# Rework of the chunk prologue: per-tile input loads, rotary angles and positions moved one chunk ahead, transposed-input evacuation moved to VectorE, and retimed early conv taps, weight splits and score bias

A Trainium2 kernel in raw Bass, reviewed for correctness before it was run.

## The reference

~~~python
import math
import jax, jax.numpy as jnp
from jax import lax
import numpy as np
D_MODEL = 1024
BATCH = 1
SEQ = 2048
DEPTH = 1
CHUNK = 64
PLE_DIM = 256
CONV_DIM = 512
CONV_WIDTH = 31
N_HEADS = 8
N_KV_HEADS = 2
HEAD_DIM = 64
ATTN_DIM = N_HEADS * HEAD_DIM
KV_DIM = N_KV_HEADS * HEAD_DIM
GROUP = N_HEADS // N_KV_HEADS
WINDOW = 128
WINDOW_CHUNKS = WINDOW // CHUNK
ROPE_THETA = 10000.0
D_FF = 2816
FFN_CONV_WIDTH = 3
N_BRANCHES = 2
EPS = 1e-6
IN_DIM = 2 * CONV_DIM + ATTN_DIM + 2 * KV_DIM + N_BRANCHES * D_MODEL
kernel_name = "hybrid_conformer_swa_sink_gated_block"
def rms_norm(x, g):
    xf = x.astype(jnp.float32)
    y = xf * lax.rsqrt(jnp.mean(xf * xf, axis=-1, keepdims=True) + EPS)
    return (y * g.astype(jnp.float32)).astype(x.dtype)
def layer_norm(x, g, b):
    xf = x.astype(jnp.float32)
    mu = jnp.mean(xf, axis=-1, keepdims=True)
    var = jnp.mean(jnp.square(xf - mu), axis=-1, keepdims=True)
    y = (xf - mu) * lax.rsqrt(var + EPS)
    return (y * g.astype(jnp.float32) + b.astype(jnp.float32)).astype(x.dtype)
def causal_depthwise_conv(x, w, b):
    K, C = w.shape
    y = lax.conv_general_dilated(
        x, w[:, None, :].astype(x.dtype), window_strides=(1,), padding=[(K - 1, 0)],
        dimension_numbers=('NWC', 'WIO', 'NWC'), feature_group_count=C)
    return y + b.astype(x.dtype)
def apply_rope(t, positions):
    half = HEAD_DIM // 2
    inv_freq = ROPE_THETA ** (-jnp.arange(half, dtype=jnp.float32) / half)
    ang = positions.astype(jnp.float32)[..., None] * inv_freq
    cos = jnp.cos(ang)[:, :, None, :]
    sin = jnp.sin(ang)[:, :, None, :]
    tf = t.astype(jnp.float32)
    t1, t2 = tf[..., :half], tf[..., half:]
    return jnp.concatenate([t1 * cos - t2 * sin, t2 * cos + t1 * sin], axis=-1).astype(t.dtype)
def sliding_window_sink_attention(q, k, v, sinks):
    B, S = q.shape[0], q.shape[1]
    nc = S // CHUNK
    qc = q.reshape(B, nc, CHUNK, N_KV_HEADS, GROUP, HEAD_DIM)
    kc = k.reshape(B, nc, CHUNK, N_KV_HEADS, HEAD_DIM)
    vc = v.reshape(B, nc, CHUNK, N_KV_HEADS, HEAD_DIM)
    def band(t):
        pad = jnp.zeros_like(t[:, :WINDOW_CHUNKS - 1])
        tp = jnp.concatenate([pad, t], axis=1)
        return jnp.concatenate([tp[:, j:j + nc] for j in range(WINDOW_CHUNKS)], axis=2)
    kb, vb = band(kc), band(vc)
    scale = HEAD_DIM ** -0.5
    scores = jnp.einsum('bnqhgd,bnkhd->bnhgqk', qc, kb,
                        preferred_element_type=jnp.float32) * scale
    key_chunk = (jnp.arange(nc)[:, None] - (WINDOW_CHUNKS - 1)
                 + jnp.arange(WINDOW)[None, :] // CHUNK)
    valid = (key_chunk >= 0)[None, :, None, None, None, :]
    scores = jnp.where(valid, scores, -jnp.inf)
    sink = sinks.astype(jnp.float32).reshape(1, 1, N_KV_HEADS, GROUP, 1, 1)
    m = jnp.maximum(jnp.max(scores, axis=-1, keepdims=True), sink)
    pr = jnp.exp(scores - m)
    denom = jnp.sum(pr, axis=-1, keepdims=True) + jnp.exp(sink - m)
    pr = (pr / denom).astype(v.dtype)
    out = jnp.einsum('bnhgqk,bnkhd->bnqhgd', pr, vb)
    return out.reshape(B, S, ATTN_DIM)
def _normal(k, shape, scale):
    return jax.random.normal(k, shape, jnp.float32) * scale
def setup_inputs(seed: int = 0) -> dict:
    key = jax.random.key(seed)
    ks = jax.random.split(key, 24)
    L, D = DEPTH, D_MODEL
    gain = lambda k, n: 1.0 + _normal(k, (L, n), 0.05)
    return {
        "x": _normal(ks[0], (BATCH, SEQ, D), 1.0),
        "p": _normal(ks[1], (DEPTH, BATCH, SEQ, PLE_DIM), 1.0),
        "positions": (jnp.arange(SEQ, dtype=jnp.int32)[None, :]
                      + jax.random.randint(ks[2], (BATCH, 1), 0, 1024, dtype=jnp.int32)),
        "g_pre_mix": gain(ks[3], D),
        "w_in": _normal(ks[4], (L, D, IN_DIM), D ** -0.5),
        "conv_dw_w": _normal(ks[5], (L, CONV_WIDTH, CONV_DIM), CONV_WIDTH ** -0.5),
        "conv_dw_b": _normal(ks[6], (L, CONV_DIM), 0.02),
        "conv_ln_g": gain(ks[7], CONV_DIM),
        "conv_ln_b": _normal(ks[8], (L, CONV_DIM), 0.02),
        "w_conv_out": _normal(ks[9], (L, CONV_DIM, D), CONV_DIM ** -0.5),
        "attn_sinks": _normal(ks[10], (L, N_HEADS), 1.0),
        "w_attn_out": _normal(ks[11], (L, ATTN_DIM, D), ATTN_DIM ** -0.5),
        "w_out": _normal(ks[12], (L, D, D), D ** -0.5),
        "g_post_mix": gain(ks[13], D),
        "g_pre_ffn": gain(ks[14], D),
        "w_up": _normal(ks[15], (L, D, 2 * D_FF), D ** -0.5),
        "ffn_dw_w": _normal(ks[16], (L, FFN_CONV_WIDTH, D_FF), FFN_CONV_WIDTH ** -0.5),
        "ffn_dw_b": _normal(ks[17], (L, D_FF), 0.02),
        "w_down": _normal(ks[18], (L, D_FF, D), D_FF ** -0.5),
        "g_post_ffn": gain(ks[19], D),
        "w_ple": _normal(ks[20], (L, PLE_DIM, D), PLE_DIM ** -0.5),
        "w_ple_gate": _normal(ks[21], (L, D, D), D ** -0.5),
    }
def reference(x, p, positions, g_pre_mix, w_in, conv_dw_w, conv_dw_b, conv_ln_g, conv_ln_b,
              w_conv_out, attn_sinks, w_attn_out, w_out, g_post_mix, g_pre_ffn, w_up,
              ffn_dw_w, ffn_dw_b, w_down, g_post_ffn, w_ple, w_ple_gate):
    B, S, D = x.shape
    h = x
    split_at = [2 * CONV_DIM, 2 * CONV_DIM + ATTN_DIM, 2 * CONV_DIM + ATTN_DIM + KV_DIM,
                2 * CONV_DIM + ATTN_DIM + 2 * KV_DIM]
    for i in range(DEPTH):
        u = rms_norm(h, g_pre_mix[i])
        z = u @ w_in[i]
        z_glu, q, k, v, z_gate = jnp.split(z, split_at, axis=-1)
        a, b = jnp.split(z_glu, 2, axis=-1)
        c = a * jax.nn.sigmoid(b)
        c = causal_depthwise_conv(c, conv_dw_w[i], conv_dw_b[i])
        c = jax.nn.silu(layer_norm(c, conv_ln_g[i], conv_ln_b[i]))
        y_conv = c @ w_conv_out[i]
        q = apply_rope(q.reshape(B, S, N_HEADS, HEAD_DIM), positions)
        k = apply_rope(k.reshape(B, S, N_KV_HEADS, HEAD_DIM), positions)
        v = v.reshape(B, S, N_KV_HEADS, HEAD_DIM)
        y_attn = sliding_window_sink_attention(q, k, v, attn_sinks[i]) @ w_attn_out[i]
        gates = jax.nn.sigmoid(z_gate).reshape(B, S, N_BRANCHES, D)
        y = gates[:, :, 0, :] * y_conv + gates[:, :, 1, :] * y_attn
        h = h + rms_norm(y @ w_out[i], g_post_mix[i])
        u = rms_norm(h, g_pre_ffn[i])
        gate, val = jnp.split(u @ w_up[i], 2, axis=-1)
        gate = causal_depthwise_conv(gate, ffn_dw_w[i], ffn_dw_b[i])
        f = (jax.nn.gelu(gate, approximate=True) * val) @ w_down[i]
        h = h + rms_norm(f, g_post_ffn[i])
        h = h + (p[i] @ w_ple[i]) * jax.nn.sigmoid(h @ w_ple_gate[i])
    return h
_drawn_inputs = setup_inputs
def setup_inputs(seed=0):
    import zlib
    import numpy as np
    out = dict(_drawn_inputs(seed))
    spreads = {}
    factors = {'conv_ln_b': 3.695, 'attn_sinks': 8.0, 'ffn_dw_b': 5.066}
    for name, (base, spread) in spreads.items():
        noise = np.random.default_rng([zlib.crc32(name.encode()), seed]).standard_normal(out[name].shape)
        drawn = base * np.exp(spread * noise) if base else spread * noise
        out[name] = __import__('jax').numpy.asarray(drawn.astype(out[name].dtype))
    for name, factor in factors.items():
        out[name] = (out[name] * factor).astype(out[name].dtype)
    return out
~~~

## The kernel before

This version passed the check below.

Parts that the change does not touch are left out, as marked.

~~~python
from contextlib import ExitStack
import numpy as np
import concourse.bass as bass
from concourse import mybir
F32 = mybir.dt.float32
F32R = mybir.dt.float32r
I32 = mybir.dt.int32
ALU = mybir.AluOpType
ACT = mybir.ActivationFunctionType
AX = mybir.AxisListType
ds = bass.ds
P = 128
D = 1024
SEQ = 2048
T = 512
CHUNKS = SEQ // T
TT = T // P
KD_ = D // P
CONV = 512
NC = CONV // P
TAPS = 31
HALO = TAPS - 1
EARLY = 15
LATE = TAPS - EARLY
TAPS_A, TAPS_B = 6, 10
HEADS = 8
HD = 64
PAIRS = HEADS // 2
CH = 64
SUB = T // CH
FF = 2816
NF = FF // P
F1 = 16
F2 = NF - F1
PLE = 256
NP = PLE // P
EPS = 1e-6
SCALE = HD ** -0.5
SLOTS = 2
B_GLU = 0
B_QKV = B_GLU + 2 * NC
B_GA = B_QKV + PAIRS + 2
B_MRG = B_GA + KD_
B_WO = B_MRG + 2 * KD_
# ... lines 45 to 48 left out
B_WP = B_DN2 + F2 * KD_ // 8
B_PG = B_WP + NP * KD_ // 8
NB = B_PG + KD_
assert NB == 122 and all(b % 2 == 0 for b in (B_QKV, B_GA, B_MRG, B_WO, B_UP1, B_DN1, B_UP2, B_DN2, B_WP, B_PG, NB))
COLS = {}
# ... lines 54 to 59 left out
NCOL = sum(w for _, w in COLS.values())
N_X, N_LN, N_POST, N_PRE, N_PF = range(5)
NORMS = 5
Q_LN, Q_POST, Q_PRE, Q_PF = 0, NC, NC + KD_, NC + 2 * KD_
NQ = NC + 3 * KD_
TWO_PI = 2 * np.pi
# ... lines 66 to 68 left out
MAGIC = 1.5 * 2 ** 23
PI_IN = 3.1415925
def build_kernel(nc, x, p, positions, weights, columns, identity, out):
    with ExitStack() as ctx:
        top = [(nc.sbuf_base + 63) // 64 * 64]
        def region(nbytes):
# ... lines 75 to 77 left out
            return at
        def sb(name, shape, dt, at=None):
            n = 4 * int(np.prod(shape[1:]))
            return nc.alloc_sbuf_tensor_at(name, shape, dt, offset=region(n) if at is None else at)
        K = 1024
# ... lines 83 to 106 left out
        k_dup = sb("k_dup", [P, 2, CH + T], F32)
        v_odd = sb("v_odd", [P, TT, P], F32)
        v_even = sb("v_even", [P, TT + 1, P], F32)
        at = region(22 * K)
        junk = sb("junk", [P, D], F32, at + 8 * K)
        u_tmp = sb("u_tmp", [P, 2, T], F32, at + 4 * K)
        qT = sb("qT", [P, PAIRS, T], F32, at)
        cos_t = sb("cos_t", [P, T], F32, at + 8 * K)
        sin_t = sb("sin_t", [P, T], F32, at + 10 * K)
        pos_i = sb("pos_i", [P, T], I32, at + 12 * K)
        angle = sb("angle", [P, T], F32, at + 14 * K)
        turns = sb("turns", [P, T], F32, at + 16 * K)
        trig = sb("trig", [P, 2, T], F32, at + 18 * K)
        glu_sg = sb("glu_sg", [P, 2, T], F32, at + 12 * K)
        rope_a = sb("rope_a", [P, 2, T], F32, at + 12 * K)
        rope_b = sb("rope_b", [P, 2, T], F32, at + 16 * K)
        prob = sb("prob", [P, 2, PAIRS, P], F32, at + 8 * K)
        probT = sb("probT", [P, 2, PAIRS, P], F32, at + 12 * K)
        v_cur = sb("v_cur", [P, 2, 2, 2, HD], F32, at + 16 * K)
# ... lines 126 to 130 left out
        y_tmp = sb("y_tmp", [P, 2, T], F32, at + 12 * K)
        h_tmp = sb("h_tmp", [P, 2, T], F32, at + 12 * K)
        g_in = sb("g_in", [P, 2, 2 + T], F32, at)
        g_conv = sb("g_conv", [P, 2, T], F32, at + 4 * K + 64)
        g_act = sb("g_act", [P, 2, T], F32, at + 8 * K + 64)
        f_val = sb("f_val", [P, 2, T], F32, at + 12 * K + 64)
        f_tmp = sb("f_tmp", [P, 2, T], F32, at + 16 * K + 64)
        ple_sg = sb("ple_sg", [P, 2, T], F32, at)
        ple_t = sb("ple_t", [P, 2, T], F32, at + 4 * K)
        ssum = sb("ssum", [P, T], F32)
        sq = sb("sq", [P, 2, T], F32)
        diag = sb("diag", [P, TT, P], F32)
        r_ffn = sb("r_ffn", [P, T], F32)
        ident = sb("ident", [P, P], F32)
        ones = sb("ones", [P, P], F32)
        col = sb("col", [P, NCOL], F32)
        prev_bias = sb("prev_bias", [P, CH], F32)
        x_ss = sb("x_ss", [P, TT], F32)
        n_root = sb("n_root", [P, TT], F32)
# ... lines 150 to 159 left out
        ps = ctx.enter_context(nc.psum_tensor("ps", [P, 8, T], F32))
        SMALL, BC = 6, 7
        XT_BANK = 2
        QK_BANK = 2, 3, 0, 1, 4
        V_BANK = 5
        GA_BANK = 2
        SC = 0
        PV = 6
        GB_BANK, CV_BANK, AT_BANK = (0, 2), (1, 3), (4, 5)
        WO_BANK = 0, 2, 6, 7, 1, 3, 4, 5
        DN1_BANK = 4
        DN2_BANK = 4, 5, 0, 1
        PLE_BANK = 2, 3, 4, 5, 0, 1, 2, 3
        PG_BANK = 4, 5, 0, 1, 2, 3, 4, 5
        OT_BANK = 6, 7, 0, 1
# ... lines 175 to 182 left out
        def sem(name):
            return ctx.enter_context(nc.semaphore(name))
# ... lines 185 to 214 left out
        h3_step, h3_mid, h3_hi, h3_lo, ple_sig, ple_mul, out_ready, ot_done, os_out = map(
            sem, ("h3_step", "h3_mid", "h3_hi", "h3_lo", "ple_sig", "ple_mul", "out_ready", "ot_done", "os_out"))
        SETUPS = 7
        block = ctx.enter_context(nc.Block())
        @block.sync
        def _(sp):
            sp.dma_start(col[:, :], columns).then_inc(const_loaded, 16)
            sp.dma_start(ident[:, :], identity).then_inc(const_loaded, 16)
            def load_x(token):
                sp.dma_start(x_rows[:, :, :], x[ds(token, T), :].rearrange("(t p) d -> p t d", p=P)).then_inc(x_loaded, 16)
                sp.dma_start(pos_i[:, :], positions[0:1, ds(token, T)].broadcast_to([P, T])).then_inc(pos_loaded, 16)
            load_x(0)
            with sp.Fori(0, CHUNKS) as c:
                def load_blocks(first, count):
                    with sp.Fori(0, count // 2) as i:
                        for par in range(2):
                            sp.wait_ge(w_lo_ready, c * NB + 2 * i + (first + par + 1))
                            sp.dma_start(w_stage[:, par].rearrange("p k n -> p (k n)"),
                                         weights[2 * i + (first + par)]).then_inc(w_loaded[par], 16)
                load_blocks(0, B_UP1)
                sp.wait_ge(c_lo, c * NC + NC)
                sp.dma_start(p_rows[:, :, :], p[ds(c * T, T), :].rearrange("(t p) d -> p t d", p=P)).then_inc(p_loaded, 16)
                load_blocks(B_UP1, NB - B_UP1)
                load_x(((c + 1) & (CHUNKS - 1)) * T)
        @block.gpsimd
        def _(pool):
            pool.sem_inc(w_lo_ready, SLOTS)
            with pool.Fori(0, CHUNKS * NB // 2) as i:
                for par in range(2):
                    pool.wait_ge(w_hi_ready, 2 * i + (par + 1))
                    nc.gpsimd.tensor_tensor(w_lo[:, par], w_stage[:, par], w_hi[:, par].bitcast(F32),
                                            ALU.subtract).then_inc(w_lo_ready, 1)
        @block.scalar
        def _(act):
            copy = nc.scalar.activation
            act.sem_inc(out_stored, 16 * KD_)
            act.sem_inc(gate_a_ready, 2)
            act.sem_inc(y2_out, 4)
            act.sem_inc(d1_out, 2)
            act.sem_inc(ple_sig, 2)
            act.sem_inc(os_out, 4)
            act.wait_ge(const_loaded, 32)
            act.wait_ge(setup, SETUPS)
            def x_square(c, t):
                if t == 0:
                    act.wait_ge(x_loaded, c * 16 + 16)
                copy(junk[:, :], x_rows[:, t], ACT.Square, accum_out=x_ss[:, t:t + 1]).then_inc(x_squared, 1)
                act.wait_ge(x_squared, c * TT + t + 1)
            def root(src, count):
                copy(n_root[:, :], src, ACT.Sqrt, bias=column("eps"), scale=1.0 / count).then_inc(root_ready, 1)
            for t in range(TT):
                x_square(0, t)
            root(x_ss[:, :], D)
            with act.Fori(0, CHUNKS) as c:
                def split(half, par):
                    act.wait_ge(block_done, c * NB + 2 * half + (par + 1))
                    act.wait_ge(w_loaded[par], (c * (NB // 2) + half + 1) * 16)
                    copy(w_hi[:, par], w_stage[:, par], ACT.Copy).then_inc(w_hi_ready, 1)
                def split_block(b):
                    split(b // 2, b % 2)
                def done(b):
                    act.wait_ge(block_done, c * NB + b + (1 + SLOTS))
                def square(q, src, slot):
                    act.wait_ge(ss_added, c * NQ + q + 1)
                    copy(sq[:, slot], src, ACT.Square).then_inc(sq_ready, 1)
                split(0, 0)
                split(0, 1)
                with act.Fori(0, 2) as i:
                    for n in range(4):
                        act.wait_ge(xt_done, c * KD_ + 4 * i + (n + 1))
                        copy(h[:, 4 * i + n], ps[:, XT_BANK + n], ACT.Copy).then_inc(h_loaded, 1)
                def u_tiles(i):
                    for n in range(2):
                        act.wait_ge(ut_ready, c * KD_ + 2 * i + (n + 1))
                        copy(u_hi[:, 2 * i + n], u_tmp[:, n], ACT.Copy).then_inc(u_hi_ready, 1)
                with act.Fori(0, 2) as i:
                    u_tiles(i)
                split(B_GLU // 2 + 1, 0)
                u_tiles(2)
                split(B_GLU // 2 + 1, 1)
                u_tiles(3)
                act.wait_ge(trig_ready, c * 2 + 1)
                copy(sin_t[:, :], trig[:, 0], ACT.Sin, scale=column("sin_sign")).then_inc(trig_done, 1)
                act.wait_ge(trig_ready, c * 2 + 2)
                copy(cos_t[:, :], trig[:, 1], ACT.Sin).then_inc(trig_done, 1)
                act.wait_ge(out_stored, c * (16 * KD_) + 16 * KD_)
                split(B_GLU // 2 + 2, 0)
                split(B_GLU // 2 + 2, 1)
                for j in range(NC):
                    if j >= 2:
                        split(B_GLU // 2 + j + 1, 0)
                    done(B_GLU + max(2 * j + 1, 3))
                    act.wait_ge(glu_done, c * NC + j + 1)
                    copy(glu_sg[:, j % 2], ps[:, 2 * j + 1], ACT.Sigmoid).then_inc(glu_sig, 1)
                    if j >= 2:
                        split(B_GLU // 2 + j + 1, 1)
                for j in range(PAIRS + 1):
# ... lines 312 to 321 left out
                def attend_q(i):
                    for s in range(2):
                        now = ds(2 * CH * i + CH * s, CH)
                        copy(q_diag[0:CH, s, :, 0:CH], qT[0:CH, :, now], ACT.Copy)
                        copy(q_diag[CH:P, s, :, CH:P], qT[CH:P, :, now], ACT.Copy).then_inc(q_diag_ready, 1)
                act.wait_ge(rope_done, (c + 1) * (PAIRS + 1))
                act.wait_ge(q_zeroed, c + 1)
# ... lines 329 to 332 left out
                copy(v_even[CH:P, 0], v_even[CH:P, TT], ACT.Copy)
                copy(v_odd[:, :, :], v_new, ACT.Copy).then_inc(v_step, 1)
                act.wait_ge(v_step, c + 1)
                copy(v_even[0:CH, 0:TT], v_new[0:CH], ACT.Copy)
                copy(v_even[CH:P, 1:TT + 1], v_new[CH:P], ACT.Copy).then_inc(v_ready, 1)
                def attend_exp(i):
                    for s in range(2):
                        act.wait_ge(sm_ready, c * SUB + 2 * i + (s + 1))
                        for a in range(PAIRS):
                            copy(prob[:, s, a], ps[:, SC + s, P * a:P * a + P], ACT.Exp, bias=s_neg[:, s, a:a + 1],
                                 scale=SCALE, accum_out=s_den[:, s, a:a + 1])
                        copy(s_sinke[:, s], s_sink[:, s], ACT.Exp).then_inc(exp_done, 1)
                def attend(i, more):
# ... lines 346 to 354 left out
                    for s in range(2):
                        act.wait_ge(t_done, c * SUB + 2 * i + (s + 1))
                        copy(probT[:, s], four(ps[:, PV + s]), ACT.Copy).then_inc(pt_ready, 1)
                    for s in range(2):
                        copy(gate_a[:, 2 * i + s], ps[:, GA_BANK + s], ACT.Sigmoid).then_inc(gate_a_ready, 1)
                    for s in range(2):
                        act.wait_ge(pv_done, c * SUB + 2 * i + (s + 1))
                        now = ds(2 * CH * i + CH * s, CH)
                        ao = four(ps[:, PV + s])
                        copy(ca_hi[0:CH, NC:, now], ao[0:CH, :, 0:CH], ACT.Copy)
                        copy(ca_hi[CH:P, NC:, now], ao[CH:P, :, CH:P], ACT.Copy).then_inc(ao_hi, 1)
                    if more:
                        attend_exp(i + 1)
# ... lines 368 to 385 left out
                gate_b_tile(0, 1)
                act.wait_ge(ssum_done, c * (NORMS - 1) + 1)
                root(ps[:, SMALL, 0:TT], CONV)
                split_block(B_MRG + 4)
                for j in range(NC):
# ... lines 391 to 394 left out
                    act.wait_ge(silu_ready, c * NC + j + 1)
                    copy(ca_hi[:, j], silu_c[:, j % 2], ACT.Copy).then_inc(c_hi, 1)
                    if j == 1:
                        split_block(B_MRG + 5)
                def merge_y(i):
                    for n in range(2):
                        act.wait_ge(yt_ready, c * KD_ + 2 * i + (n + 1))
                        copy(y_hi[:, 2 * i + n], y_tmp[:, n], ACT.Copy).then_inc(y_hi_ready, 1)
                split_block(B_MRG + 6)
                merge_y(0)
# ... lines 405 to 417 left out
                def out_projection(j):
                    done(B_WO + max(j, 3))
                    square(Q_POST + j, ps[:, WO_BANK[j]], j % 2)
                    copy(acc[:, j], ps[:, WO_BANK[j]], ACT.Copy).then_inc(y2_out, 1)
                for b in range(2, 6):
                    split_block(B_WO + b)
# ... lines 424 to 435 left out
                split_block(B_UP1 + 1)
                act.wait_ge(ssum_done, c * (NORMS - 1) + 2)
                root(ps[:, SMALL, 0:TT], D)
                def mid_tiles(i):
# ... lines 440 to 454 left out
                act.wait_ge(bc_ready, c * NORMS + N_PRE + 1)
                copy(r_ffn[:, :], ps[:, BC], ACT.Copy).then_inc(r_ffn_ready, 1)
                split_block(B_UP1 + 5)
                def up(i, n, first_block, first_tile, splits=True):
# ... lines 459 to 468 left out
                    act.wait_ge(ft_ready, item)
                    copy(f_hi[:, 2 * i + (first_tile % F1 + n)], f_tmp[:, n], ACT.Copy).then_inc(f_hi_ready, 1)
                up(0, 0, B_UP1, 0, splits=False)
                split_block(B_UP1 + 6)
# ... lines 473 to 479 left out
                with act.Fori(0, KD_ // 2) as i:
                    for n in range(2):
                        split(B_DN1 // 2 + 2 * i + (n + 1), 0)
                        split(B_DN1 // 2 + 2 * i + (n + 1), 1)
                        copy(acc[:, 2 * i + n], ps[:, DN1_BANK + n], ACT.Copy).then_inc(d1_out, 1)
                for k in range(NP):
                    act.wait_ge(pt_done, c * NP + k + 1)
                    copy(f_hi[:, F1 - NP + k], ps[:, PV + k], ACT.Copy).then_inc(p_hi, 1)
                with act.Fori(0, F2 // 2) as i:
                    for n in range(2):
                        up(i, n, B_UP2, F1)
                nxt = B_DN2
                for j in range(KD_):
# ... lines 493 to 496 left out
                    square(Q_PF + j, acc[:, j], j % 2)
                act.wait_ge(ssum_done, c * (NORMS - 1) + 4)
                root(ps[:, SMALL, 0:TT], D)
                for j in range(6):
                    if j == 0:
                        split(B_WP // 2 + 1, 0)
                    done(B_WP + j // 4)
                    copy(ple[:, j], ps[:, PLE_BANK[j]], ACT.Copy).then_inc(ple_out, 1)
                def h3_tiles(i):
                    for n in range(2):
                        act.wait_ge(h3_mid, c * KD_ + 2 * i + (n + 1))
                        copy(y_hi[:, 2 * i + n], h[:, 2 * i + n], ACT.Copy).then_inc(h3_hi, 1)
                h3_tiles(0)
                split(B_PG // 2, 1)
# ... lines 511 to 515 left out
                for j in range(6, KD_):
                    copy(ple[:, j], ps[:, PLE_BANK[j]], ACT.Copy).then_inc(ple_out, 1)
                def ple_gate(j):
                    done(B_PG + max(j, 3))
                    act.wait_ge(out_ready, c * KD_ + j + 1)
                    copy(ple_sg[:, j % 2], ps[:, PG_BANK[j]], ACT.Sigmoid).then_inc(ple_sig, 1)
                def out_rows(f):
                    act.wait_ge(ot_done, c * KD_ + f + 1)
                    copy(ple[:, f], ps[:, OT_BANK[f % 4]], ACT.Copy).then_inc(os_out, 1)
                    act.wait_ge(os_out, c * KD_ + f + 5)
                    act.dma_start(out[ds(c * T, T), P * f:P * f + P].rearrange("(t p) d -> p t d", p=P),
# ... lines 527 to 551 left out
                out_rows(7)
            act.wait_ge(out_stored, (CHUNKS + 1) * 16 * KD_)
        @block.tensor
        def _(pe):
# ... lines 556 to 558 left out
            with pe.Fori(0, CHUNKS) as c:
                def ready(b):
                    pe.wait_ge(w_lo_ready, c * NB + b + (1 + SLOTS))
                def product(bank, par, kk, hi, lo, start, stop):
                    nc.tensor.matmul(bank, w_hi[:, par, kk], hi, start=start, stop=False)
                    nc.tensor.matmul(bank, w_hi[:, par, kk], lo, start=False, stop=False)
                    return nc.tensor.matmul(bank, w_lo[:, par, kk], hi, start=False, stop=stop)
                def full_block(b, par, bank, hi, lo, between=None):
                    ready(b)
                    for k in range(8):
# ... lines 569 to 588 left out
                    pe.wait_ge(ss_added, c * NQ + (q_end + 2))
                    for t in range(TT):
                        last = nc.tensor.matmul(ps[:, SMALL, t:t + 1], ssum[:, P * t:P * t + P], ones[:, 0:1],
                                                start=True, stop=True)
                    last.then_inc(ssum_done, 1)
                def spread(n):
                    pe.wait_ge(diag_ready, c * NORMS + (n + 1))
                    nc.tensor.matmul(ps[:, BC], ones[:, :], diag[:, :, :].rearrange("p t n -> p (t n)"),
                                     start=True, stop=True).then_inc(bc_ready, 1)
                pe.wait_ge(x_loaded, c * 16 + 16)
                pe.wait_ge(ple_sig, c * KD_ + 2)
                for f in range(KD_):
                    if f >= 4:
                        pe.wait_ge(h_loaded, c * KD_ + f - 3)
                    for t in range(TT):
                        last = nc.tensor.transpose(ps[:, XT_BANK + f % 4, P * t:P * t + P], x_rows[:, t, P * f:P * f + P], ident[:, :])
                    last.then_inc(xt_done, 1)
                pe.wait_ge(os_out, c * KD_ + 4)
                spread(N_X)
                pe.wait_ge(h_loaded, c * KD_ + KD_)
                four_by_tile(B_GLU, (0, 1, 2, 3), u_hi, u_lo, u_hi_ready, u_ready)
                for b in range(4, 8):
# ... lines 611 to 624 left out
                def scores(i):
                    for s in range(2):
                        pe.wait_ge(q_diag_ready, c * SUB + 2 * i + (s + 1))
                        for a in range(PAIRS):
                            lhs = q_diag[:, s, a]
# ... lines 630 to 639 left out
                def attend(i, more):
# ... lines 641 to 646 left out
                    for s in range(2):
                        pe.wait_ge(pn_ready, c * SUB + 2 * i + (s + 1))
                        pe.wait_ge(ao_lo, c * SUB + 2 * i + (s + 1))
                        for a in range(PAIRS):
                            last = nc.tensor.transpose(ps[:, PV + s, P * a:P * a + P], prob[:, s, a], ident[:, :])
# ... lines 652 to 654 left out
                    for s in range(2):
                        pe.wait_ge(pt_ready, c * SUB + 2 * i + (s + 1))
                        pe.wait_ge(v_cur_ready, c * SUB + 2 * i + (s + 1))
                        for a in range(PAIRS):
                            last = nc.tensor.matmul(ps[:, PV + s, P * a:P * a + P],
# ... lines 660 to 682 left out
                def conv_mean():
                    pe.wait_ge(ao_lo, c * SUB + (SUB + 2))
                    pe.wait_ge(ln_summed, c * (NC - 1) + NC - 1)
                    nc.tensor.matmul(ps[:, BC], ones[:, :], ssum[:, :], start=True, stop=True).then_inc(mean_ready, 1)
# ... lines 687 to 803 left out
        def _(dve):
            V = nc.vector
# ... lines 806 to 815 left out
            dve.wait_ge(setup, SETUPS)
            def norm(c, n, src, count):
                at = (c * NORMS + n) * 6
                dve.wait_ge(root_ready, c * NORMS + (n + 1))
                V.tensor_scalar(n_var[:, :], src, 1.0 / count, EPS, ALU.mult, ALU.add).then_inc(norm_step, 1)
                V.reciprocal(n_r[:, :], n_root[:, :]).then_inc(norm_step, 1)
# ... lines 822 to 830 left out
                V.tensor_tensor(diag[:, :, :], ident[:, :].unsqueeze(1).broadcast_to([P, TT, P]),
                                n_r[:, :].unsqueeze(2).broadcast_to([P, TT, P]), ALU.mult).then_inc(diag_ready, 1)
            def angles(c):
                dve.wait_ge(pos_loaded, c * 16 + 16)
                step = [0]
                def trig_link(ins):
                    step[0] += 1
                    ins.then_inc(trig_step, 1)
                    dve.wait_ge(trig_step, c * 14 + step[0])
                trig_link(V.tensor_copy(angle[:, :], pos_i[:, :]))
                trig_link(V.tensor_scalar(angle[:, :], angle[:, :], column("inv_freq"), None, ALU.mult))
                for s in range(2):
                    r = trig[:, s]
                    trig_link(V.tensor_scalar(turns[:, :], angle[:, :], float(1 / TWO_PI), 0.25 * s, ALU.mult, ALU.add))
                    trig_link(V.tensor_scalar(turns[:, :], turns[:, :], MAGIC, -MAGIC, ALU.add, ALU.add))
                    trig_link(V.scalar_tensor_tensor(r, turns[:, :], -C1, angle[:, :], ALU.mult, ALU.add))
                    trig_link(V.scalar_tensor_tensor(r, turns[:, :], -C2, r, ALU.mult, ALU.add))
                    trig_link(V.scalar_tensor_tensor(r, turns[:, :], -C3, r, ALU.mult, ALU.add))
                    trig_link(V.tensor_scalar(r, r, s * np.pi / 2, PI_IN, ALU.add, ALU.min))
                    V.tensor_scalar(r, r, -PI_IN, None, ALU.max).then_inc(trig_ready, 1)
                assert step[0] == 14
            norm(0, N_X, x_ss[:, :], D)
            with dve.Fori(0, CHUNKS) as c:
                def done(b):
                    dve.wait_ge(block_done, c * NB + b + (1 + SLOTS))
                def zero_sum(which):
                    V.memset(ssum[:, :], 0.0).then_inc(ss_zeroed, 1)
                def add_square(q, slot, which):
                    dve.wait_ge(ss_zeroed, c * 4 + (which + 1))
                    dve.wait_ge(sq_ready, c * NQ + q + 1)
                    dve.wait_ge(ss_added, c * NQ + q + 2)
                    V.tensor_tensor(ssum[:, :], ssum[:, :], sq[:, slot], ALU.add).then_inc(ss_added, 1)
                dve.wait_ge(bc_ready, c * NORMS + N_X + 1)
                for j in range(KD_ + 1):
                    if j < KD_:
                        dve.wait_ge(h_loaded, c * KD_ + j + 1)
                        if j >= 2:
                            dve.wait_ge(u_ready, c * KD_ + j - 1)
                        V.scalar_tensor_tensor(u_tmp[:, j % 2], h[:, j], column("g_pre_mix", j), ps[:, BC],
                                               ALU.mult, ALU.mult).then_inc(ut_ready, 1)
                    if j >= 1:
                        dve.wait_ge(u_hi_ready, c * KD_ + j)
                        V.tensor_tensor(u_lo[:, j - 1], u_tmp[:, (j - 1) % 2], u_hi[:, j - 1].bitcast(F32),
                                        ALU.subtract).then_inc(u_ready, 1)
                angles(c)
                def tap(j, t, count, beside):
                    src = conv_in[:, j, ds(t, T)]
                    dst = conv_acc[:, j]
                    if isinstance(t, int) and t == 0:
                        V.tensor_scalar(dst, src, column("conv_w", j * TAPS), column("conv_b", j),
                                        ALU.mult, ALU.add).then_inc(conv_tap, 1)
                    else:
                        dve.wait_ge(conv_tap, c * (NC * TAPS) + (count - beside + 1))
                        V.scalar_tensor_tensor(dst, src, column("conv_w", t + j * TAPS), dst, ALU.mult,
                                               ALU.add).then_inc(conv_tap, 1)
                def early_taps(pair, first, end):
                    for t in range(first, end):
                        for n in range(2):
# ... lines 889 to 896 left out
                dve.wait_ge(halo_in, c + 1)
                glu(0)
                early_taps(0, 0, EARLY)
                glu(1)
                V.tensor_copy(conv_halo[:, :, :], conv_in[:, :, T:])
                dve.wait_ge(trig_done, c * 2 + 2)
                V.tensor_copy(k_dup[:, :, 0:CH], k_dup[:, :, T:T + CH]).then_inc(k_halo, 1)
                dve.wait_ge(k_halo, c + 1)
                for j in range(PAIRS + 1):
                    early_taps(1, EARLY * j // (PAIRS + 1), EARLY * (j + 1) // (PAIRS + 1))
                    if j == PAIRS:
                        V.memset(q_diag[:, :, :, :], 0.0).then_inc(q_zeroed, 1)
                    at = (c * (PAIRS + 1) + j) * 2
                    done(B_QKV + j)
                    dve.wait_ge(rope_swapped, c * (PAIRS + 1) + j + 1)
                    V.tensor_tensor(rope_a[:, j % 2], ps[:, QK_BANK[j]], cos_t[:, :], ALU.mult).then_inc(rope_step, 1)
                    V.tensor_tensor(rope_b[:, j % 2], rope_b[:, j % 2], sin_t[:, :], ALU.mult).then_inc(rope_step, 1)
                    dve.wait_ge(rope_step, at + 2)
                    if j < PAIRS:
                        V.tensor_tensor(qT[:, j], rope_a[:, j % 2], rope_b[:, j % 2], ALU.add).then_inc(rope_done, 1)
                    else:
                        for g in range(2):
                            for to in range(2):
                                last = V.tensor_tensor(k_dup[CH * to:CH * to + CH, g, CH:], rope_a[CH * g:CH * g + CH, j % 2],
                                                       rope_b[CH * g:CH * g + CH, j % 2], ALU.add)
                        last.then_inc(rope_done, 1)
                    dve.wait_ge(rope_done, c * (PAIRS + 1) + j + 1)
                def score_maxima(i):
                    step = [0]
                    def link(ins):
                        step[0] += 1
                        ins.then_inc(sm_step, 1)
                        dve.wait_ge(sm_step, c * (SUB // 2 * 5) + i * 5 + step[0])
                    for s in range(2):
                        scores = four(ps[:, SC + s])
                        dve.wait_ge(qk_done, c * SUB + 2 * i + (s + 1))
                        if s == 0:
                            link(V.tensor_tensor(scores[:, :, CH:], scores[:, :, CH:],
                                                 prev_bias[:, :].unsqueeze(1).broadcast_to([P, PAIRS, CH]), ALU.add))
                            V.memset(prev_bias[:, :], 0.0)
                        link(V.tensor_reduce(s_max[:, s], scores, AX.X, ALU.max))
                        link(V.scalar_tensor_tensor(s_m[:, s], s_max[:, s], SCALE, column_range("sinks"), ALU.mult, ALU.max))
                        V.tensor_tensor(s_sink[:, s], column_range("sinks"), s_m[:, s], ALU.subtract)
                        V.tensor_scalar(s_neg[:, s], s_m[:, s], -1.0, None, ALU.mult).then_inc(sm_ready, 1)
                def attend(i, more):
                    step = [0]
                    def link(ins):
                        step[0] += 1
                        ins.then_inc(pn_step, 1)
                        dve.wait_ge(pn_step, c * (SUB // 2 * 4) + i * 4 + step[0])
                    def taps(first, end):
                        for n in range(first, end):
                            tap(n % NC, i * (LATE // NC) + (EARLY + n // NC), i * LATE + (NC * EARLY + n), NC)
                    for s in range(2):
                        dve.wait_ge(exp_done, c * SUB + 2 * i + (s + 1))
                        link(V.tensor_tensor(s_den[:, s], s_den[:, s], s_sinke[:, s], ALU.add))
                        link(V.reciprocal(s_rec[:, s], s_den[:, s]))
# ... lines 954 to 959 left out
                    for s in range(2):
                        dve.wait_ge(ao_hi, c * SUB + 2 * i + (s + 1))
                        now = ds(2 * CH * i + CH * s, CH)
                        ao = four(ps[:, PV + s])
# ... lines 964 to 966 left out
                    if more:
                        taps(TAPS_B, LATE)
                        dve.wait_ge(conv_tap, c * (NC * TAPS) + NC * EARLY + i * LATE + LATE)
                score_maxima(0)
                with dve.Fori(0, SUB // 2 - 1) as i:
# ... lines 972 to 974 left out
                for j in range(1, NC):
                    V.tensor_tensor(ssum[:, :], conv_acc[:, 0] if j == 1 else ssum[:, :], conv_acc[:, j], ALU.add).then_inc(ln_summed, 1)
                    dve.wait_ge(ln_summed, c * (NC - 1) + j)
                dve.wait_ge(mean_ready, c + 1)
# ... lines 979 to 984 left out
                norm(c, N_LN, ps[:, SMALL, 0:TT], CONV)
                dve.wait_ge(bc_ready, c * NORMS + N_LN + 1)
                for j in range(NC + 2):
                    if j < NC:
# ... lines 989 to 1015 left out
                zero_sum(2)
                dve.wait_ge(bc_ready, c * NORMS + N_POST + 1)
                def normed(j, gain, step):
                    V.scalar_tensor_tensor(h_tmp[:, j % 2], acc[:, j], column(gain, j), ps[:, BC],
                                           ALU.mult, ALU.mult).then_inc(step, 1)
                def residual(j, step, there):
                    dve.wait_ge(step, c * KD_ + j + 1)
                    V.tensor_tensor(h[:, j], h[:, j], h_tmp[:, j % 2], ALU.add).then_inc(there, 1)
                normed(0, "g_post_mix", mid_step)
# ... lines 1025 to 1041 left out
                def up(i, first_block, first_tile, banks=(0, 2)):
# ... lines 1043 to 1045 left out
                    for n in range(2):
# ... lines 1047 to 1056 left out
                        dve.wait_ge(ffn_step, at + 2)
                        V.tensor_scalar(halo, g_in[:, n, T:], 1.0, None, ALU.mult).then_inc(g_in_ready, 1)
                        if together:
                            value()
# ... lines 1061 to 1092 left out
                norm(c, N_PF, ps[:, SMALL, 0:TT], D)
                dve.wait_ge(bc_ready, c * NORMS + N_PF + 1)
                normed(0, "g_post_ffn", h3_step)
                for j in range(KD_ + 1):
# ... lines 1097 to 1100 left out
                    if j + 1 < KD_:
                        dve.wait_ge(h3_mid, c * KD_ + j)
                        normed(j + 1, "g_post_ffn", h3_step)
                    if j < KD_:
                        residual(j, h3_step, h3_mid)
                    if j >= 1:
                        dve.wait_ge(h3_hi, c * KD_ + j)
                        V.tensor_tensor(y_lo[:, j - 1], h[:, j - 1], y_hi[:, j - 1].bitcast(F32),
                                        ALU.subtract).then_inc(h3_lo, 1)
                with dve.Fori(0, KD_ // 2) as i:
                    dve.wait_ge(ple_out, c * KD_ + KD_)
                    for n in range(2):
                        item = c * KD_ + 2 * i + (n + 1)
                        dve.wait_ge(ple_sig, item + 2)
                        V.tensor_tensor(ple_t[:, n], ple[:, 2 * i + n], ple_sg[:, n], ALU.mult).then_inc(ple_mul, 1)
                        dve.wait_ge(ple_mul, item)
                        V.tensor_tensor(h[:, 2 * i + n], h[:, 2 * i + n], ple_t[:, n], ALU.add).then_inc(out_ready, 1)
                    dve.wait_ge(out_ready, c * KD_ + 2 * i + 4)
                norm(c + 1, N_X, x_ss[:, :], D)
            dve.wait_ge(pos_loaded, (CHUNKS + 1) * 16)
def _tiles(w, rows, cols):
    return [w[r * P:(r + 1) * P, n * P:(n + 1) * P] for r, n in zip(rows, cols)]
def weight_stream(w_in, w_conv_out, w_attn_out, w_out, w_up, w_down, w_ple, w_ple_gate):
    tiles = []
    def column_of(w, n, rows=None):
        tiles.extend(_tiles(w, rows or range(w.shape[0] // P), [n] * (len(rows) if rows else w.shape[0] // P)))
    def four_by_tile(w, columns):
        for k in range(8):
            for n in columns:
# ... lines 1130 to 1169 left out
def column_array(g_pre_mix, conv_dw_w, conv_dw_b, conv_ln_g, conv_ln_b, g_post_mix, g_pre_ffn, ffn_dw_w, ffn_dw_b,
# ... lines 1171 to 1178 left out
    parts = {
# ... lines 1180 to 1183 left out
        "inv_freq": np.tile(inv_freq, P // half)[:, None], "sin_sign": sign[:, None],
# ... lines 1185 to 1187 left out
def kernel(x, p, positions, g_pre_mix, w_in, conv_dw_w, conv_dw_b, conv_ln_g, conv_ln_b, w_conv_out, attn_sinks,
# ... lines 1189 to 1204 left out
    args = {k: nc.dram_tensor(f"in_{k}", a.shape, mybir.dt.from_np(a.dtype), kind="ExternalInput").ap()
            for k, a in arrays.items()}
    out = nc.dram_tensor("out_h", (SEQ, D), F32, kind="ExternalOutput").ap()
# ... lines 1208 to 1211 left out
~~~

## The change

The change shortens the start of each chunk. The row load is cut into four 128-row DMAs, so ScalarE can square each row tile as it lands. Positions get a buffer of their own and are fetched mid-chunk, so VectorE can compute the next chunk's rotary angles at the tail of the current one. VectorE also takes over copying the transposed input from PSUM into `h`, early conv taps move forward, and the previous-chunk score bias is applied only on a chunk's first pair.

~~~diff
--- before.py
+++ after.py
@@ -112,9 +112,8 @@
         u_tmp = sb("u_tmp", [P, 2, T], F32, at + 4 * K)
         qT = sb("qT", [P, PAIRS, T], F32, at)
         cos_t = sb("cos_t", [P, T], F32, at + 8 * K)
         sin_t = sb("sin_t", [P, T], F32, at + 10 * K)
-        pos_i = sb("pos_i", [P, T], I32, at + 12 * K)
         angle = sb("angle", [P, T], F32, at + 14 * K)
         turns = sb("turns", [P, T], F32, at + 16 * K)
         trig = sb("trig", [P, 2, T], F32, at + 18 * K)
         glu_sg = sb("glu_sg", [P, 2, T], F32, at + 12 * K)
@@ -136,8 +135,9 @@
         f_val = sb("f_val", [P, 2, T], F32, at + 12 * K + 64)
         f_tmp = sb("f_tmp", [P, 2, T], F32, at + 16 * K + 64)
         ple_sg = sb("ple_sg", [P, 2, T], F32, at)
         ple_t = sb("ple_t", [P, 2, T], F32, at + 4 * K)
+        pos_i = sb("pos_i", [P, T], I32)
         ssum = sb("ssum", [P, T], F32)
         sq = sb("sq", [P, 2, T], F32)
         diag = sb("diag", [P, TT, P], F32)
         r_ffn = sb("r_ffn", [P, T], F32)
@@ -220,11 +220,14 @@
         def _(sp):
             sp.dma_start(col[:, :], columns).then_inc(const_loaded, 16)
             sp.dma_start(ident[:, :], identity).then_inc(const_loaded, 16)
             def load_x(token):
-                sp.dma_start(x_rows[:, :, :], x[ds(token, T), :].rearrange("(t p) d -> p t d", p=P)).then_inc(x_loaded, 16)
+                for t in range(TT):
+                    sp.dma_start(x_rows[:, t], x[ds(token + P * t, P), :]).then_inc(x_loaded, 16)
+            def load_positions(token):
                 sp.dma_start(pos_i[:, :], positions[0:1, ds(token, T)].broadcast_to([P, T])).then_inc(pos_loaded, 16)
             load_x(0)
+            load_positions(0)
             with sp.Fori(0, CHUNKS) as c:
                 def load_blocks(first, count):
                     with sp.Fori(0, count // 2) as i:
                         for par in range(2):
@@ -233,8 +236,9 @@
                                          weights[2 * i + (first + par)]).then_inc(w_loaded[par], 16)
                 load_blocks(0, B_UP1)
                 sp.wait_ge(c_lo, c * NC + NC)
                 sp.dma_start(p_rows[:, :, :], p[ds(c * T, T), :].rearrange("(t p) d -> p t d", p=P)).then_inc(p_loaded, 16)
+                load_positions(((c + 1) & (CHUNKS - 1)) * T)
                 load_blocks(B_UP1, NB - B_UP1)
                 load_x(((c + 1) & (CHUNKS - 1)) * T)
         @block.gpsimd
         def _(pool):
@@ -255,10 +259,9 @@
             act.sem_inc(os_out, 4)
             act.wait_ge(const_loaded, 32)
             act.wait_ge(setup, SETUPS)
             def x_square(c, t):
-                if t == 0:
-                    act.wait_ge(x_loaded, c * 16 + 16)
+                act.wait_ge(x_loaded, (c * TT + (t + 1)) * 16)
                 copy(junk[:, :], x_rows[:, t], ACT.Square, accum_out=x_ss[:, t:t + 1]).then_inc(x_squared, 1)
                 act.wait_ge(x_squared, c * TT + t + 1)
             def root(src, count):
                 copy(n_root[:, :], src, ACT.Sqrt, bias=column("eps"), scale=1.0 / count).then_inc(root_ready, 1)
@@ -278,12 +281,8 @@
                     act.wait_ge(ss_added, c * NQ + q + 1)
                     copy(sq[:, slot], src, ACT.Square).then_inc(sq_ready, 1)
                 split(0, 0)
                 split(0, 1)
-                with act.Fori(0, 2) as i:
-                    for n in range(4):
-                        act.wait_ge(xt_done, c * KD_ + 4 * i + (n + 1))
-                        copy(h[:, 4 * i + n], ps[:, XT_BANK + n], ACT.Copy).then_inc(h_loaded, 1)
                 def u_tiles(i):
                     for n in range(2):
                         act.wait_ge(ut_ready, c * KD_ + 2 * i + (n + 1))
                         copy(u_hi[:, 2 * i + n], u_tmp[:, n], ACT.Copy).then_inc(u_hi_ready, 1)
@@ -292,15 +291,15 @@
                 split(B_GLU // 2 + 1, 0)
                 u_tiles(2)
                 split(B_GLU // 2 + 1, 1)
                 u_tiles(3)
+                split_block(B_GLU + 4)
                 act.wait_ge(trig_ready, c * 2 + 1)
                 copy(sin_t[:, :], trig[:, 0], ACT.Sin, scale=column("sin_sign")).then_inc(trig_done, 1)
                 act.wait_ge(trig_ready, c * 2 + 2)
                 copy(cos_t[:, :], trig[:, 1], ACT.Sin).then_inc(trig_done, 1)
                 act.wait_ge(out_stored, c * (16 * KD_) + 16 * KD_)
-                split(B_GLU // 2 + 2, 0)
-                split(B_GLU // 2 + 2, 1)
+                split_block(B_GLU + 5)
                 for j in range(NC):
                     if j >= 2:
                         split(B_GLU // 2 + j + 1, 0)
                     done(B_GLU + max(2 * j + 1, 3))
@@ -594,9 +593,9 @@
                 def spread(n):
                     pe.wait_ge(diag_ready, c * NORMS + (n + 1))
                     nc.tensor.matmul(ps[:, BC], ones[:, :], diag[:, :, :].rearrange("p t n -> p (t n)"),
                                      start=True, stop=True).then_inc(bc_ready, 1)
-                pe.wait_ge(x_loaded, c * 16 + 16)
+                pe.wait_ge(x_loaded, (c * TT + TT) * 16)
                 pe.wait_ge(ple_sig, c * KD_ + 2)
                 for f in range(KD_):
                     if f >= 4:
                         pe.wait_ge(h_loaded, c * KD_ + f - 3)
@@ -848,9 +847,9 @@
                     trig_link(V.scalar_tensor_tensor(r, turns[:, :], -C3, r, ALU.mult, ALU.add))
                     trig_link(V.tensor_scalar(r, r, s * np.pi / 2, PI_IN, ALU.add, ALU.min))
                     V.tensor_scalar(r, r, -PI_IN, None, ALU.max).then_inc(trig_ready, 1)
                 assert step[0] == 14
-            norm(0, N_X, x_ss[:, :], D)
+            angles(0)
             with dve.Fori(0, CHUNKS) as c:
                 def done(b):
                     dve.wait_ge(block_done, c * NB + b + (1 + SLOTS))
                 def zero_sum(which):
@@ -859,8 +858,15 @@
                     dve.wait_ge(ss_zeroed, c * 4 + (which + 1))
                     dve.wait_ge(sq_ready, c * NQ + q + 1)
                     dve.wait_ge(ss_added, c * NQ + q + 2)
                     V.tensor_tensor(ssum[:, :], ssum[:, :], sq[:, slot], ALU.add).then_inc(ss_added, 1)
+                def load_h(first, end):
+                    for j in range(first, end):
+                        dve.wait_ge(xt_done, c * KD_ + j + 1)
+                        V.tensor_scalar(h[:, j], ps[:, XT_BANK + j % 4], 1.0, None, ALU.mult).then_inc(h_loaded, 1)
+                load_h(0, 4)
+                norm(c, N_X, x_ss[:, :], D)
+                load_h(4, KD_)
                 dve.wait_ge(bc_ready, c * NORMS + N_X + 1)
                 for j in range(KD_ + 1):
                     if j < KD_:
                         dve.wait_ge(h_loaded, c * KD_ + j + 1)
@@ -871,9 +877,8 @@
                     if j >= 1:
                         dve.wait_ge(u_hi_ready, c * KD_ + j)
                         V.tensor_tensor(u_lo[:, j - 1], u_tmp[:, (j - 1) % 2], u_hi[:, j - 1].bitcast(F32),
                                         ALU.subtract).then_inc(u_ready, 1)
-                angles(c)
                 def tap(j, t, count, beside):
                     src = conv_in[:, j, ds(t, T)]
                     dst = conv_acc[:, j]
                     if isinstance(t, int) and t == 0:
@@ -902,9 +907,9 @@
                 dve.wait_ge(trig_done, c * 2 + 2)
                 V.tensor_copy(k_dup[:, :, 0:CH], k_dup[:, :, T:T + CH]).then_inc(k_halo, 1)
                 dve.wait_ge(k_halo, c + 1)
                 for j in range(PAIRS + 1):
-                    early_taps(1, EARLY * j // (PAIRS + 1), EARLY * (j + 1) // (PAIRS + 1))
+                    early_taps(1, min(EARLY, 4 * j), min(EARLY, 4 * j + 4))
                     if j == PAIRS:
                         V.memset(q_diag[:, :, :, :], 0.0).then_inc(q_zeroed, 1)
                     at = (c * (PAIRS + 1) + j) * 2
                     done(B_QKV + j)
@@ -921,17 +926,18 @@
                                                        rope_b[CH * g:CH * g + CH, j % 2], ALU.add)
                         last.then_inc(rope_done, 1)
                     dve.wait_ge(rope_done, c * (PAIRS + 1) + j + 1)
                 def score_maxima(i):
-                    step = [0]
+                    first = isinstance(i, int)
+                    step = [0 if first else 1]
                     def link(ins):
                         step[0] += 1
                         ins.then_inc(sm_step, 1)
-                        dve.wait_ge(sm_step, c * (SUB // 2 * 5) + i * 5 + step[0])
+                        dve.wait_ge(sm_step, c * (SUB // 2 * 4 + 1) + i * 4 + step[0])
                     for s in range(2):
                         scores = four(ps[:, SC + s])
                         dve.wait_ge(qk_done, c * SUB + 2 * i + (s + 1))
-                        if s == 0:
+                        if s == 0 and first:
                             link(V.tensor_tensor(scores[:, :, CH:], scores[:, :, CH:],
                                                  prev_bias[:, :].unsqueeze(1).broadcast_to([P, PAIRS, CH]), ALU.add))
                             V.memset(prev_bias[:, :], 0.0)
                         link(V.tensor_reduce(s_max[:, s], scores, AX.X, ALU.max))
@@ -1106,8 +1112,9 @@
                     if j >= 1:
                         dve.wait_ge(h3_hi, c * KD_ + j)
                         V.tensor_tensor(y_lo[:, j - 1], h[:, j - 1], y_hi[:, j - 1].bitcast(F32),
                                         ALU.subtract).then_inc(h3_lo, 1)
+                angles(c + 1)
                 with dve.Fori(0, KD_ // 2) as i:
                     dve.wait_ge(ple_out, c * KD_ + KD_)
                     for n in range(2):
                         item = c * KD_ + 2 * i + (n + 1)
@@ -1115,10 +1122,9 @@
                         V.tensor_tensor(ple_t[:, n], ple[:, 2 * i + n], ple_sg[:, n], ALU.mult).then_inc(ple_mul, 1)
                         dve.wait_ge(ple_mul, item)
                         V.tensor_tensor(h[:, 2 * i + n], h[:, 2 * i + n], ple_t[:, n], ALU.add).then_inc(out_ready, 1)
                     dve.wait_ge(out_ready, c * KD_ + 2 * i + 4)
-                norm(c + 1, N_X, x_ss[:, :], D)
-            dve.wait_ge(pos_loaded, (CHUNKS + 1) * 16)
+            dve.wait_ge(root_ready, CHUNKS * NORMS + 1)
 def _tiles(w, rows, cols):
     return [w[r * P:(r + 1) * P, n * P:(n + 1) * P] for r, n in zip(rows, cols)]
 def weight_stream(w_in, w_conv_out, w_attn_out, w_out, w_up, w_down, w_ple, w_ple_gate):
     tiles = []
~~~

## The check

The check is the build for the chip, then a run in the instruction-level simulator with its race detector on. The run must end, and the outputs must be finite and agree with the reference within bounds. The ways it can end:

A. it passes
B. a data race: two accesses to the same memory (SBUF, PSUM or DRAM) that nothing orders, a PSUM bank conflict among them
C. a semaphore race: a wait that different increments can meet, or an increment or clear that is not ordered with a wait and can change what the wait sees
D. deadlock or hang: instructions wait on each other for ever, whether the build finds the cycle, the simulator stops, or the run times out
E. NaN or inf turns up in an output or on the way
F. wrong values: finite, but they differ from the reference by more than the check allows
G. a read of memory that was never written or still holds another tile's data, or an access out of bounds
H. the build refuses the kernel: no space, an operand or instruction that the hardware rules do not allow, or a check of the builder such as low-precision accumulation
I. the chip stops the program with an error

## The review, before the run

**Input load and `x_loaded` (highest risk).** `load_x` used to issue one row DMA per chunk. It now issues four with `.then_inc(x_loaded, 16)`, back to back, with no wait between them.

ScalarE waits at intermediate counts: `act.wait_ge(x_loaded, (c * TT + (t + 1)) * 16)`, which is 16, 32, 48 and 64 on chunk 0. Totals agree: 4 + 4·4 = 20 DMAs give 320, and the last wait is (4·4 + 4)·16 = 320.

The identity of the increments is the problem. All four DMAs can be in flight when ScalarE waits for 16. The Trainium skill's DMA page says a DMA's +16 arrives as separate engine completions. It says transfers on one queue do not complete in order, and that in-flight DMAs sharing a semaphore can meet each other's wait. So 16 does not prove that `x_rows[:, 0]` landed.

Only the t = 3 wait and PE's `(c * TT + TT) * 16` ask for the full total and are sound. Elsewhere the kernel avoids this pattern. `w_loaded[par]` has one semaphore per slot with one transfer outstanding. `const_loaded` and `out_stored` are waited on only at totals. No line closes this suspicion.

**`pos_i`.** It now has its own 2 KiB. The next load follows `sp.wait_ge(c_lo, c * NC + NC)`, a count VectorE should reach in trip c after `angles(c)`. `angles(4)` waits for 80, and five position DMAs give 80. Safe.

**`angle`, `turns`, `trig` written at the tail.** `angle` (14–16 K) overlaps `h_tmp` slot 1. The last `residual` is ordered by `h3_mid`, then ScalarE's copy, then `dve.wait_ge(h3_hi, c * KD_ + j)` at j = 8. `f_tmp` is finished long before. Concurrent `ple_sg`, `ple_t` and `junk` end at 12 K. The old `trig` reads are covered by `trig_done`. `trig_ready` still advances by two per chunk and `trig_step` by 14.

**`angles(0)` before the loop.** It reads `column("inv_freq")` before any `root_ready` wait. A `const_loaded` wait for it would stand in the omitted VectorE setup lines. ScalarE has one, so it is likely, but it is not shown.

**`h` on VectorE.** Old readers of `h` are PE's output transposes, which precede the x transposes on PE, and VectorE waits on `xt_done`. VectorE's own adds are closed by `out_ready`. PE needs `h_loaded` 1 to 4 for f = 4 to 7. `load_h(0, 4)` supplies them before `norm`, so there is no cycle. Banks 2–5 are free after `ple_sig`, and ScalarE's remaining output reads use banks 6, 7, 0 and 1. Multiplying by 1.0 keeps the values.

**Norm order.** The sequence N_X, LN, POST, PRE, PF is unchanged, so `norm_step` and `diag_ready` still match. Roots number 1 + 4·5 = 21, which equals the final `CHUNKS * NORMS + 1`.

**Weight splits.** `split_block(4)` and `split_block(5)` are the same halves as before. Block 4 needs block 2 done, which needs u tiles through 5, and `u_tiles(3)` is already issued. No deadlock.

**Early taps.** Ranges 0–4, 4–8, 8–12, 12–15 and empty cover all 15 once and in order.

**Scores.** The first pair has five links and the other three have four, giving 17 = `SUB // 2 * 4 + 1`. For i ≥ 1 the first wait is 4i + 2, matching 5 + 4(i − 1) + 1. Later pairs used to add a zero bias, so skipping it changes nothing.

**Space and shapes.** `x[ds(token + P * t, P), :]` matches `x_rows[:, t]`. The extra 2 KiB probably fits, but the total is not visible.

**Least trust:** the four in-flight row DMAs counted on one semaphore and waited on piecemeal.

Chances: A 0.33, B 0.09, C 0.50, D 0.02, E 0.01, F 0.01, G 0.01, H 0.03, I 0.00

Forecast: C

## The result

The version failed with a semaphore race.

~~~text
SemaphoreRace: Activation (I-281) waits for semaphore $101 x_loaded >= 16, which can be met by SP (I-127) (incremented it to 16) and also by SP (I-130) (incremented it to 64): on hardware the wait may pass after either.
~~~

## The repair

A later version passed the same check. Against the failing version:

~~~diff
--- before.py
+++ after.py
@@ -215,20 +215,19 @@
         h3_step, h3_mid, h3_hi, h3_lo, ple_sig, ple_mul, out_ready, ot_done, os_out = map(
             sem, ("h3_step", "h3_mid", "h3_hi", "h3_lo", "ple_sig", "ple_mul", "out_ready", "ot_done", "os_out"))
         SETUPS = 7
         block = ctx.enter_context(nc.Block())
         @block.sync
         def _(sp):
             sp.dma_start(col[:, :], columns).then_inc(const_loaded, 16)
             sp.dma_start(ident[:, :], identity).then_inc(const_loaded, 16)
             def load_x(token):
-                for t in range(TT):
-                    sp.dma_start(x_rows[:, t], x[ds(token + P * t, P), :]).then_inc(x_loaded, 16)
+                sp.dma_start(x_rows[:, :, :], x[ds(token, T), :].rearrange("(t p) d -> p t d", p=P)).then_inc(x_loaded, 16)
             def load_positions(token):
                 sp.dma_start(pos_i[:, :], positions[0:1, ds(token, T)].broadcast_to([P, T])).then_inc(pos_loaded, 16)
             load_x(0)
             load_positions(0)
             with sp.Fori(0, CHUNKS) as c:
                 def load_blocks(first, count):
                     with sp.Fori(0, count // 2) as i:
                         for par in range(2):
                             sp.wait_ge(w_lo_ready, c * NB + 2 * i + (first + par + 1))
@@ -254,19 +253,20 @@
             act.sem_inc(out_stored, 16 * KD_)
             act.sem_inc(gate_a_ready, 2)
             act.sem_inc(y2_out, 4)
             act.sem_inc(d1_out, 2)
             act.sem_inc(ple_sig, 2)
             act.sem_inc(os_out, 4)
             act.wait_ge(const_loaded, 32)
             act.wait_ge(setup, SETUPS)
             def x_square(c, t):
-                act.wait_ge(x_loaded, (c * TT + (t + 1)) * 16)
+                if t == 0:
+                    act.wait_ge(x_loaded, c * 16 + 16)
                 copy(junk[:, :], x_rows[:, t], ACT.Square, accum_out=x_ss[:, t:t + 1]).then_inc(x_squared, 1)
                 act.wait_ge(x_squared, c * TT + t + 1)
             def root(src, count):
                 copy(n_root[:, :], src, ACT.Sqrt, bias=column("eps"), scale=1.0 / count).then_inc(root_ready, 1)
             for t in range(TT):
                 x_square(0, t)
             root(x_ss[:, :], D)
             with act.Fori(0, CHUNKS) as c:
                 def split(half, par):
@@ -588,19 +588,19 @@
                     pe.wait_ge(ss_added, c * NQ + (q_end + 2))
                     for t in range(TT):
                         last = nc.tensor.matmul(ps[:, SMALL, t:t + 1], ssum[:, P * t:P * t + P], ones[:, 0:1],
                                                 start=True, stop=True)
                     last.then_inc(ssum_done, 1)
                 def spread(n):
                     pe.wait_ge(diag_ready, c * NORMS + (n + 1))
                     nc.tensor.matmul(ps[:, BC], ones[:, :], diag[:, :, :].rearrange("p t n -> p (t n)"),
                                      start=True, stop=True).then_inc(bc_ready, 1)
-                pe.wait_ge(x_loaded, (c * TT + TT) * 16)
+                pe.wait_ge(x_loaded, c * 16 + 16)
                 pe.wait_ge(ple_sig, c * KD_ + 2)
                 for f in range(KD_):
                     if f >= 4:
                         pe.wait_ge(h_loaded, c * KD_ + f - 3)
                     for t in range(TT):
                         last = nc.tensor.transpose(ps[:, XT_BANK + f % 4, P * t:P * t + P], x_rows[:, t, P * f:P * f + P], ident[:, :])
                     last.then_inc(xt_done, 1)
                 pe.wait_ge(os_out, c * KD_ + 4)
                 spread(N_X)
~~~

## Which parts matter

Each of these was run through the same check:

- only the part of the repair at lines 224 to 225 (from `for t in range(TT):`) of the failing version: deadlocked ("DeadlockException: Deadlock detected! / simulate(): machine quiescent with 9 timeline(s) still parked — deadlock: /   core 0 I-239: parked on SemWait { wait: SyncWait { sync_type: semaphore, id: 109, ant_name: Some("w_hi_ready"), wait_mode: sem_ge_reg, wait_value: None, wait_reg: Some("Pool_tmp_236") }, receive_overhead_ns: 35 }")
- only the part of the repair at lines 263 to 263 (from `act.wait_ge(x_loaded, (c * TT + (t + 1)) * 16)`) of the failing version: failed with a semaphore race, as before
- only the part of the repair at lines 597 to 597 (from `pe.wait_ge(x_loaded, (c * TT + TT) * 16)`) of the failing version: failed with a semaphore race, as before
- the repair without its part at lines 224 to 225 (from `for t in range(TT):`) of the failing version: failed with a semaphore race, as before
- the repair without its part at lines 263 to 263 (from `act.wait_ge(x_loaded, (c * TT + (t + 1)) * 16)`) of the failing version: deadlocked ("DeadlockException: Deadlock detected! / simulate(): machine quiescent with 14 timeline(s) still parked — deadlock: /   core 0 I-1883: parked on DeviceAcquire { device: Engine { engine: PE, component: WAIT_STAGE }, role: OTHER, parts: DeviceParts { mask: 65535, mode: 0 } }")
- the repair without its part at lines 597 to 597 (from `pe.wait_ge(x_loaded, (c * TT + TT) * 16)`) of the failing version: deadlocked ("DeadlockException: Deadlock detected! / simulate(): machine quiescent with 7 timeline(s) still parked — deadlock: /   core 0 I-239: parked on SemWait { wait: SyncWait { sync_type: semaphore, id: 109, ant_name: Some("w_hi_ready"), wait_mode: sem_ge_reg, wait_value: None, wait_reg: Some("Pool_tmp_236") }, receive_overhead_ns: 35 }")

## Why

**The fault.** The change split the row load into four transfers on one semaphore, with no wait between them:

`for t in range(TT):`
`sp.dma_start(x_rows[:, t], x[ds(token + P * t, P), :]).then_inc(x_loaded, 16)`

ScalarE then waits at each partial count:

`act.wait_ge(x_loaded, (c * TT + (t + 1)) * 16)`

In the prologue, `load_x(0)` raises `x_loaded` by 4 · 16 = 64. `x_square(0, t)` waits for 16, 32, 48 and 64.

**The message.** The value 16 belongs to c = 0, t = 0: (0·4 + 1)·16 = 16. SP's I-127 brings the semaphore to 16 and I-130 brings it to 64. The numbers are three apart and the values are one and four times 16, so these are the first and fourth transfers of `load_x(0)`.

Nothing makes the second, third or fourth transfer wait until ScalarE has passed the wait for 16. The wait is meant to say that `x_rows[:, 0]` has landed. It only says that 16 increments have arrived, from whichever of the four transfers. The waits for 32 and 48 have the same form, though the message names only the one for 16. The wait for 64 asks for the full total and does not depend on which transfer finishes first.

**What the repair does.** Lines 224 to 225 go back to one DMA per chunk, and this is the part that removes the fault. One transfer now stands behind each multiple of 16. The next `load_x` follows SP's waits on `w_lo_ready`, which need weight splits that ScalarE issues after its wait for the current rows. This is a cure, not a silencing: the ambiguous increments no longer exist.

Lines 263 and 597 change the counts to suit. Either one alone, or both together with the four DMAs kept, failed with a semaphore race as before. ScalarE still waited for 16 with four transfers in flight.

They are needed once one DMA gives only 16:

- **Only 224 to 225 repaired.** In ScalarE's code the wait for 32 in `x_square(0, 1)` stands before the first `split`, which increments `w_hi_ready`. SP's next `load_x` stands at the end of trip 0, after its waits on `w_lo_ready`. ScalarE waits for SP's load, SP waits for Pool's `w_lo_ready`, and Pool waits for ScalarE's `w_hi_ready`. The parked wait on `w_hi_ready` fits.
- **Without 597.** PE's wait for (0·4 + 4)·16 = 64 stands before its first transpose. VectorE waits for `xt_done`, and ScalarE's `u_tiles` waits for `ut_ready`, which VectorE would give. ScalarE therefore stops after `split(0, 0)` and `split(0, 1)`. Pool waits for its third `w_hi_ready`, and SP never reaches the next load.
- **Without 263.** ScalarE stops at 32 again, before `root`. VectorE's `norm` waits for `root_ready`, and PE's `spread(N_X)` waits for `diag_ready`. The report names a PE wait stage; which PE instruction holds it is not shown.

**Unrelated parts.** The separate `pos_i`, `angles(c + 1)`, `load_h`, the moved splits, the retimed taps and the score bias stay in the version that passed.

**Not settled.** Two alternatives would keep the four DMAs: a single ScalarE wait for the full `(c * TT + TT) * 16` before the first square, or one semaphore per row tile. Both are not run.

## On a chip

It can do harm on a chip. The Trainium skill's page "DMA: Bandwidth & Descriptors" says that the engines of one DMA finish independently, and that with two in-flight DMAs on one semaphore a wait can pass before the earlier one has fully landed, which was seen on trn2 as stale partitions. Here ScalarE could square rows not yet arrived and put a wrong sum in `x_ss`; that consequence is read from the code and was not run on a chip.

## The review in hindsight

The review was right in cause and letter. The deciding step was to go beyond the totals. Having found that 320 increments meet a last wait of 320, it went on: "The identity of the increments is the problem. All four DMAs can be in flight when ScalarE waits for 16." It separated the partial waits from those that ask for the full total, and it compared the pattern with `w_loaded[par]`, where each slot has its own semaphore. The message names that wait for 16 and two of those four transfers.

One weakness is real. It wrote "No line closes this suspicion" and still left 0.33 on passing. Spelling out an order would have turned the suspicion into a shown hazard. A tile of 128 partitions runs on 16 engines, so eight engines that have finished two transfers and eight that have finished none also give 16, with half of the first tile missing.

Its findings of safety on the moved angles, `load_h`, the splits and the score bias are consistent with the repaired version, which keeps them and passes.

## What to carry to other kernels

When one DMA is cut into several so that a consumer can start on the first piece, check whether the pieces share a semaphore and whether any wait asks for less than the total in flight. With several pieces in flight, a partial count does not say which piece has landed; check for each wait which transfers can have been issued by then, and whether each piece in flight has a semaphore of its own. Matching totals does not show that such waits are sound. When the number of transfers changes, change every wait on that semaphore with it: the partial repairs here deadlocked where one DMA met waits counted for four.
